# A change to a kernel

A Trainium2 kernel in raw Bass. Each change is traced through the code before it is run; then its result is given, and at the end why.

## The inputs

From the reference program:

~~~python
D_MODEL = 1024
BATCH = 1
SEQ = 256
DEPTH = 2
CONV_CH = D_MODEL // 2
CONV_WIDTH = 31
SB_HEADS = 8
SB_HEAD_DIM = 64
SB_WIDTH = SB_HEADS * SB_HEAD_DIM
Q_BLOCK = 128
EV_IN = 2 * CONV_CH + 3 * SB_WIDTH
EV_OUT_IN = CONV_CH + SB_WIDTH
LRU_WIDTH = D_MODEL
LRU_BLOCKS = 8
LRU_BLOCK_SIZE = LRU_WIDTH // LRU_BLOCKS
LRU_CONV_WIDTH = 4
LRU_C = 8.0
N_GROUPS = 4
EXPERTS_PER_GROUP = 4
N_EXPERTS = N_GROUPS * EXPERTS_PER_GROUP
TOP_K = 2
GROUP_SCORE_K = 2
D_FF_EXPERT = 512
MOE_BLOCK = 128
N_EVEN = (DEPTH + 1) // 2
N_ODD = DEPTH // 2
EPS = 1e-6
HEAD_DIM = 64
D_ATTN = 512
N_ATTN_HEADS = D_ATTN // HEAD_DIM
D_SGU = 512
N_SGU_GROUPS = 4
SGU_GROUP_DIM = D_SGU // N_SGU_GROUPS
CHUNK = 128
D_MIX = D_ATTN + D_SGU
D_IN = 3 * D_ATTN + 2 * D_SGU
D_FF = 2816
DILATED_PATTERNS = ((128, 1), (512, 4), (2048, 16))
ROPE_THETA = 500000.0
ROPE_DIM = HEAD_DIM // 4
NEG_INF = -1e30
_first_inputs = second_inputs
_narrow_inputs = second_inputs
_drawn_inputs = setup_inputs
def setup_inputs(seed=0):
    out = dict(first_inputs(seed))
    for name, value in second_inputs(seed + 1).items():
        if name != "x":
            out[name + "_2"] = value
    return out
def setup_inputs(seed=0):
    import zlib
    import numpy as np
    out = dict(_drawn_inputs(seed))
    spreads = {}
    factors = {'od_rg_b': 8.0, 'od_ig_b': 3.741}
    for name, (base, spread) in spreads.items():
        noise = np.random.default_rng([zlib.crc32(name.encode()), seed]).standard_normal(out[name].shape)
        drawn = base * np.exp(spread * noise) if base else spread * noise
        out[name] = __import__('jax').numpy.asarray(drawn.astype(out[name].dtype))
    for name, factor in factors.items():
        out[name] = (out[name] * factor).astype(out[name].dtype)
    return out
~~~

## The kernel

This version passes the check below. Parts that the changes do not touch are left out, as marked.

~~~python
from contextlib import ExitStack
import numpy as np
import concourse.bass as bass
from concourse import mybir
F32 = mybir.dt.float32
F32R = mybir.dt.float32r
ALU = mybir.AluOpType
ACT = mybir.ActivationFunctionType
X = mybir.AxisListType.X
T = 256
D = 1024
KC = D // 128
NE = 16
DFF = 2816
EPS = 1e-6
CAP = 128
NRAW = 3
MARKS = []
SHARE = 0.25
SIDE = (1, 1, 0, 1, 1, 2, 1, 1)
NPAIR = 3
GRAN = 2048
NEG = -1e30
SHAPES = {
# ... lines 25 to 28 left out
    "od_rg_w": (1, 8, 128, 128), "od_rg_b": (1, D), "od_ig_w": (1, 8, 128, 128), "od_ig_b": (1, D),
    "od_lam": (1, D), "od_out_w": (1, D, D), "router_w": (D, NE), "router_b": (NE,),
    "ex_w1": (2, NE, D, 512), "ex_w3": (2, NE, D, 512), "ex_w2": (2, NE, 512, D),
    "norm_ffn1_2": (2, D), "ffn1_w_gate_2": (2, D, DFF), "ffn1_w_up_2": (2, D, DFF),
    "ffn1_w_down_2": (2, DFF, D), "norm_mix_2": (2, D), "w_in_2": (2, D, 2560),
    "sgu_ln_g_2": (2, 512), "sgu_ln_b_2": (2, 512), "sgu_w_2": (2, 4, 128, 128), "sgu_b_2": (2, 4, 128),
    "out_norm_attn_2": (2, 512), "out_norm_sgu_2": (2, 512), "w_out_2": (2, D, D),
    "norm_ffn2_2": (2, D), "ffn2_w_gate_2": (2, D, DFF), "ffn2_w_up_2": (2, D, DFF),
    "ffn2_w_down_2": (2, DFF, D), "final_norm_2": (D,),
}
def constants():
    p = np.arange(128)[:, None]
    f = np.arange(128)[None, :]
    out = {
        "ident": p == f,
        "ones": np.ones((128, 128)),
        "minushalf": np.full((128, 16), -0.5),
        "eps": np.full((128, 1), EPS),
        "ntri": -(p >= f).astype(np.float32),
        "nones": -np.ones((128, 128)),
        "below": p < f,
        "iota": np.broadcast_to(f, (128, 128)),
        "negdiag": np.where(p < f, 0.0, NEG),
    }
    cnt, neg = [], []
    for th in range(2):
        q = th * 128 + p
        k = np.arange(T)[None, :]
        n = (np.abs(q - k) <= 64).astype(np.float32) + ((q - k) % 4 == 0) + ((q - k) % 16 == 0)
        cnt.append(n)
        neg.append(np.where(n > 0, 0.0, NEG))
    out["cnt"] = np.concatenate(cnt, 1)
    out["neg"] = np.concatenate(neg, 1)
    inv = np.float32(500000.0) ** (-np.arange(0, 16, 2, dtype=np.float32) / np.float32(16))
    ang = np.concatenate([(th * 128 + p).astype(np.float32) * inv[None, :] for th in range(2)], 1)
    out["cos"] = np.cos(ang.astype(np.float32))
    out["sin"] = np.sin(ang.astype(np.float32))
    i = np.arange(4)[:, None]
    j = np.arange(4)[None, :]
    out["first"] = np.broadcast_to((j < i).astype(np.float32).reshape(1, 16), (128, 16))
    return {n: np.ascontiguousarray(a, dtype=np.float32) for n, a in out.items()}
EVEN_AT = ((5, 0), (3, 0), (3, 0), (4, 0), (0, 1), (0, 0), (2, 0), (1, 2), (1, 0), (4, 2), (0, 0), (1, 0), (1, 1), (1, 0),
           (4, 2), (31, 2), (0, 1))
EVEN_MODS = ((0, 2), (0, 3), (0, 4), (0, 5), (1, 0), (1, 1))
SUMMED = ((0, 0), (0, 1))
ODD_MODS = ((1, 2), (1, 3), (1, 4), (1, 5))
def weight_plan():
    plan = []
    def by_cols(name, idx, rows, c0, n, split=True):
        kg = min(GRAN // n, rows // 128)
        for r in range(0, rows // 128, kg):
            plan.append(((name, idx, r * 128, c0), split, kg, n))
    def by_rows(name, idx, r0, k):
        kg = min(2, k)
        for r in range(0, k, kg):
            plan.append(((name, idx, r0 + r * 128, 0), True, kg, D))
    def mod(l, v):
        for half in range(2):
            by_cols("mod_w", (l,), D, v * D + half * 512, 512, False)
    def square(name, idx, c0=0, n=2):
        for half in range(n):
            by_cols(name, idx, D, c0 + half * 512, 512)
    def feed(groups):
        for i, g in enumerate(groups):
            (w1, w3, c0, n), _ = g
            by_cols(*w1, D, c0, n)
            by_cols(*w3, D, c0, n)
            if i:
                by_rows(*groups[i - 1][1])
        by_rows(*groups[-1][1])
    def moe(l):
        for e in range(NE):
            by_cols("ex_w1", (l, e), D, 0, 512)
            if 0 < e < NE - 1:
                by_rows("ex_w2", (l, e - 1), 0, 4)
            by_cols("ex_w3", (l, e), D, 0, 512)
        by_rows("ex_w2", (l, NE - 2), 0, 4)
        by_rows("ex_w2", (l, NE - 1), 0, 4)
    def ffn(l, pre):
        feed([(((pre + "_w_gate_2", (l,)), (pre + "_w_up_2", (l,)), g * 512, 512 if g < 5 else 256),
               (pre + "_w_down_2", (l,), g * 512, 4 if g < 5 else 2)) for g in range(6)])
    mod(0, 0)
    mod(0, 1)
    square("ev_in_w", (0,), 0, 5)
    for l, v in EVEN_MODS:
        mod(l, v)
    square("ev_out_w", (0,))
    moe(0)
    square("od_in_w", (0,), D, 2)
    square("od_in_w", (0,), 0, 2)
    plan.append((("gates",), True, 16, 128))
    for l, v in ODD_MODS:
        mod(l, v)
    square("od_out_w", (0,))
    moe(1)
    for l in range(2):
        ffn(l, "ffn1")
        for half in (0, 1, 4, 2, 3):
            by_cols("w_in_2", (l,), D, half * 512, 512)
        for r in (512, 0):
            for half in range(2):
                plan.append((("w_out_2", (l,), r, half * 512), True, 4, 512))
        ffn(l, "ffn2")
    return plan
class Queue:
    def __init__(self, name, chained):
        self.name, self.chained = name, chained
        self.items, self.sem, self.n, self.last = [], None, 0, None
    def stage(self, sem):
        self.sem, self.n = sem, 0
    def add(self, fn, waits, signal=True, chain=None):
        waits = list(waits)
        if (self.chained if chain is None else chain) and self.last is not None:
            waits.append(self.last)
        tok = None
        if signal:
            self.n += 1
            tok = (self.sem, self.n)
            self.last = tok
        self.items.append((fn, waits, self.sem if signal else None, 1))
        return tok
    def enter(self, flag, tok, sem):
        self.items.append(("if", flag, [tok, self.last], None))
        self.kept = (self.sem, self.n, self.last)
        self.sem, self.n, self.last = sem, 0, None
    def leave(self):
        self.items.append((None, [self.last], None, 0))
        self.items.append(("end", None, None, None))
        self.sem, self.n, self.last = self.kept
    def add_dma(self, fn, waits, sem, value):
        self.items.append((fn, list(waits), sem, 16))
        return (sem, value)
    def emit(self, eng):
        self.run(eng, iter(self.items), {})
    def run(self, eng, items, seen):
        def wait(waits):
            for w in waits:
                if w is None:
                    continue
                s, v = w
                if seen.get(id(s), 0) < v:
                    eng.wait_ge(s, v)
                    seen[id(s)] = v
        for item in items:
            if item[0] == "end":
                return
            if item[0] == "if":
                wait(item[2])
                flag = eng.value_load(item[1])
                with eng.If(flag):
                    self.run(eng, items, dict(seen))
                continue
            fn, waits, sem, inc = item
            wait(waits)
            if fn is None:
                continue
            ins = fn(eng)
            if sem is not None:
                ins.then_inc(sem, inc)
class Bank:
    def __init__(self, t):
        self.t, self.free = t, []
class Granule:
    def __init__(self):
        self.free = self.raw = self.tok = None
def program(nc, A, out, stop=None):
    ctx = ExitStack()
    with ctx:
        base = [(nc.sbuf_base + 63) // 64 * 64]
        def sb(name, *shape, dt=F32, at=None):
            where = base[0] if at is None else at
            t = nc.alloc_sbuf_tensor_at(name, [128, *shape], dt, offset=where)
            if at is None:
                base[0] += (4 * int(np.prod(shape)) + 63) // 64 * 64
            return t
        def sem(name):
            return ctx.enter_context(nc.semaphore(name))
        PE, AC, VE, PO, SP = Queue("pe", False), Queue("act", True), Queue("dve", True), Queue("pool", True), Queue("sp", False)
        def stage(name):
            MARKS.append((name, PE.mm))
            for q in (PE, AC, VE, PO):
                q.stage(sem(f"s_{q.name}_{name}"))
        PE.mm = PE.inside = 0
        def pe(fn, *w, sig=False):
            PE.mm += PE.inside == 0
            return PE.add(fn, w, signal=sig)
        def ac(fn, *w):
            return AC.add(fn, w)
        def ve(fn, *w, chain=None):
            return VE.add(fn, w, chain=chain)
        def po(fn, *w):
            return PO.add(fn, w)
        def mm(o, lhsT, rhs, start, stop, *w, sig=False):
            return pe(lambda e: e.matmul(o, lhsT, rhs, start=start, stop=stop, skip_group_check=True), *w, sig=sig)
        def mm3(o, L, R, start, stop, *w, sig=False):
            mm(o, L[0], R[0], start, False, *w)
            mm(o, L[0], R[1], False, False)
            return mm(o, L[1], R[0], False, stop, sig=sig)
        def tr(o, i, *w, sig=False):
            return pe(lambda e: e.transpose(o, i, ident), *w, sig=sig)
        def act(o, i, func, *w, **kw):
            return ac(lambda e: e.activation(o, i, func, **kw), *w)
        def tt(o, a, b, op, *w, chain=None):
            return ve(lambda e: e.tensor_tensor(o, a, b, op), *w, chain=chain)
        def ts(o, a, s1, s2, op0, op1, *w, chain=None):
            if s2 is None:
                return ve(lambda e: e.tensor_scalar(o, a, s1, None, op0), *w, chain=chain)
            return ve(lambda e: e.tensor_scalar(o, a, s1, s2, op0, op1), *w, chain=chain)
        def stt(o, a, s, b, op0, op1, *w, chain=None):
            return ve(lambda e: e.scalar_tensor_tensor(out=o, in0=a, scalar=s, in1=b, op0=op0, op1=op1), *w, chain=chain)
        def red(o, i, op, *w):
            return ve(lambda e: e.tensor_reduce(o, i, X, op), *w)
        def recip(o, i, *w):
            return ve(lambda e: e.reciprocal(o, i), *w)
        def vcopy(o, i, *w):
            return ve(lambda e: e.tensor_copy(o, i), *w)
        def bc(ap, n, axis=1):
            a = ap.unsqueeze(axis)
            shape = list(a.shape)
            shape[axis] = n
            return a.to_broadcast(shape)
        consts = {n: a.shape[1] for n, a in constants().items()}
        cst = sb("cst", sum(consts.values()))
        C, at = {}, 0
# ... lines 253 to 260 left out
        catT = [sb(f"catT{i}", KC, T, dt=F32R) for i in "hl"]
        uT = [sb(f"uT{i}", 2, 4, T, dt=F32R, at=at + 8192 * n) for n, i in enumerate("hl")]
        acc = sb("acc", 2, D)
        gbc = sb("gbc", 2, D)
# ... lines 265 to 278 left out
        def over(name, where, *shape):
            return sb(name, *shape, dt=F32R, at=arena_at + 4 * where)
        htok = [over(f"htok{i}", 2048 * n, 2, D) for n, i in enumerate("hl")]
        xg = [[x[:, :, 0:2 * CAP] for x in hT], [over(f"xg{i}", 4096 + 2048 * n, KC, 2 * CAP) for n, i in enumerate("hl")]]
        ug = [x[:, 0:2, :].rearrange("p a b -> p (a b)")[:, 0:4 * CAP].rearrange("p (f c) -> p f c", f=4) for x in catT]
        yg = [x[:, 4:8, :].rearrange("p a b -> p (a b)") for x in catT]
        G = [over(f"G{i}", 8192 + 4 * CAP * i, 2, 2 * CAP) for i in range(2)]
        GT = [over(f"GT{i}", 12288 + 256 * i, 2, 128) for i in range(3)]
# ... lines 287 to 292 left out
        banks = [Bank(ctx.enter_context(nc.psum_tensor(f"bank{i}", [128, 512], F32))) for i in range(8)]
        def region(at, *shape):
            n = int(np.prod(shape))
            a = arena[:, at:at + n]
            if len(shape) == 1:
                return a
            names = "abcd"[:len(shape)]
            return a.rearrange(f"p ({' '.join(names)}) -> p {' '.join(names)}", **dict(zip(names, shape)))
# ... lines 301 to 309 left out
        def row_tile(k, parts):
            at = 0
            for src in parts:
                n = src.shape[0]
                AC.add_dma(lambda e, at=at, n=n, src=src: e.dma_start(rows[at:at + n, k, :], src), [], s_rows, 0)
                row_tile.n += 16
                at += n
            return at
        row_tile.n = 0
        def flat(name):
            a = A[name]
            k = len(a.shape)
            if k == 1:
                return a.rearrange("(k p) -> k p", p=128)
            if k == 2:
                return a.rearrange("a (k p) -> (a k) p", p=128)
            return a.rearrange("a b (k p) -> (a b k) p", p=128)
# ... lines 327 to 337 left out
        def source(key):
            name, idx, r0, c0 = key
            w = A[name]
            for i in idx:
                w = w[i]
            return w[r0:, c0:]
        def shape_of(t, k, n):
            return t[:, 0:k * n].rearrange("p (k n) -> p k n", k=k)
# ... lines 346 to 374 left out
        def summed(key):
            return key[0] == "mod_w" and key[2] > 0 and (key[1][0], key[3] // D) in SUMMED
# ... lines 377 to 411 left out
        def advance():
            while issue() or convert():
                pass
# ... lines 415 to 423 left out
            def release(tok):
                g.free = [tok]
                if not g.split:
                    raw_free[i] = [tok]
            g.release = release
            return g
        def weight(name, idx, rows, c0, n):
            kg = min(GRAN // n, rows // 128)
            for r in range(0, rows // 128, kg):
                yield r, take_weight(name, idx, r * 128, c0)
        turns = {}
        def bank(*among):
            key = among
            i = turns.get(key, 0)
            turns[key] = i + 1
            return banks[among[i % len(among)]]
        def take(b):
            w, b.free = b.free, []
            return w
        def free(b, *toks):
            b.free = b.free + [t for t in toks if t is not None]
        def pair(t, *idx):
            return [x[idx] for x in t]
        def tok_major(src, name, idx, c0, bs, *waits, rows=D):
            ws = [take(b) for b in bs]
            K = rows // 128
            for r, g in weight(name, idx, rows, c0, 512):
                for th, b in enumerate(bs):
                    for c in range(g.k):
                        t = mm3(b.t[:, :], [x[:, r + c, th * 128:(th + 1) * 128] for x in src],
                                [x[:, c, :] for x in g.views], r + c == 0, r + c == K - 1,
                                *g.tok, *waits, *ws[th], sig=c == g.k - 1)
                    bs[th].done = t
                g.release(t)
            return [b.done for b in bs]
        def chan_major(src, name, idx, c0, n, bs, *waits):
            ws = [take(b) for b in bs]
            for r, g in weight(name, idx, D, c0, n):
                for f in range(n // 128):
                    o = bs[f // 2].t[:, (f % 2) * T:(f % 2 + 1) * T]
                    for c in range(g.k):
                        t = mm3(o, [x[:, c, f * 128:(f + 1) * 128] for x in g.views], [x[:, r + c, :] for x in src],
                                r + c == 0 and f % 2 == 0, r + c == KC - 1,
                                *g.tok, *waits, *ws[f // 2], sig=c == g.k - 1)
                    bs[f // 2].done = t
                g.release(t)
            return [b.done for b in bs]
        def split(dst, src, *w):
            a = act(dst[0], src, ACT.Copy, *w)
            return tt(dst[1], src, dst[0].bitcast(F32), ALU.subtract, a)
        state = {"x": [t_x, t_x], "xq": {(th, nh): t_x for th in range(2) for nh in range(2)}, "hT": None, "cat": []}
        def rstd(at, n, of, *w):
            t = ts(small[:, at:at + n], small[:, at:at + n], 1.0 / of, EPS, ALU.mult, ALU.add, *w)
            return po(lambda e: e.tensor_tensor(small[:, at + n:at + 2 * n], small[:, at:at + n], C["minushalf"][:, 0:n],
                                                ALU.pow), t, t_cst)
        def x_rms(sq):
            for nh in range(2):
                for th in range(2):
                    h5 = slice(nh * 512, nh * 512 + 512)
                    a = act(sq[:, th, h5], xres[:, th, h5], ACT.Square, state["xq"][th, nh], state["arena"],
                            accum_out=small[:, 2 * th + nh:2 * th + nh + 1])
            t = red(small[:, 4:6], small[:, 0:4].rearrange("p (t n) -> p t n", t=2), ALU.add, a)
            return rstd(4, 2, D, t), a
        def turn_x(scale):
            for c in range(KC):
                b = bank(0, 1, 2, 3)
# ... lines 490 to 499 left out
            return r
        def norm_T(scale, shift, *waits, pairs=True):
            xn = region(12288, 2, D)
            r, _ = x_rms(xn)
# ... lines 504 to 509 left out
            for c in range(KC):
# ... lines 511 to 515 left out
                if shift is None:
                    hi, lo = pair(hT, slice(None), c)
                    a = act(hi, b.t[:, 0:T], ACT.Copy, t, *waits, *state.get("hT_free", []), scale=scale[:, c:c + 1])
                    e = stt(lo, b.t[:, 0:T], scale[:, c:c + 1], hi.bitcast(F32), ALU.mult, ALU.subtract, a)
                elif c % 2:
                    e = act(o, b.t[:, 0:T], ACT.Identity, t, *waits, scale=scale[:, c:c + 1], bias=shift[:, c:c + 1])
                else:
                    e = ts(o, b.t[:, 0:T], scale[:, c:c + 1], shift[:, c:c + 1], ALU.mult, ALU.add, t, *waits)
                    e0 = e
                free(b, e)
# ... lines 526 to 551 left out
        class Mods:
            def __init__(self, vectors, bs):
                self.todo = [(l, v, half) for l, v in vectors for half in range(2)]
                self.bs, self.n, self.turns, self.tok = bs, 0, None, {}
# ... lines 556 to 573 left out
            def half(self):
# ... lines 575 to 607 left out
                self.n += 1
            def fill(self, n):
                for _ in range(min(n, len(self.todo))):
                    self.half()
            def finish(self):
                self.fill(99)
                self.turn()
        gn = [0, 0]
        def residual(name, idx, gate, *waits):
            done = []
            for nh in range(2):
                bs = [bank(4, 5, 6, 7) for _ in range(2)]
                tb = tok_major(catT, name, idx, nh * 512, bs, *waits)
                for th in range(2):
                    b, t = bs[th], tb[th]
                    o = xres[:, th, nh * 512:(nh + 1) * 512]
                    if gate is None:
                        t2 = tt(o, b.t[:, :], o, ALU.add, t)
                        free(b, t2)
                    else:
                        tmp = acc[:, th, nh * 512:(nh + 1) * 512]
                        t2 = tt(tmp, b.t[:, :], gate[:, nh * 512:(nh + 1) * 512], ALU.mult, t)
                        free(b, t2)
                        t2 = tt(o, o, tmp, ALU.add)
                    state["xq"][th, nh] = t2
                    done.append(t2)
            state["x"] = [done[-1]]
            state["cat_free"] = [t]
            return done[-1]
        class Feed:
            def __init__(self):
                self.pending, self.n, self.last_u = None, 0, {}
# ... lines 640 to 678 left out
            def finish(self):
                self.down()
        feed = Feed()
        def moe(l, k):
# ... lines 683 to 700 left out
            S = lambda at, n: small[:, 64 + at:64 + at + n]
# ... lines 702 to 813 left out
            def rows_times(name, e, b, between, *waits):
                w = take(b)
                for r, g in weight(name, (l, e), D, 0, 512):
                    for c in range(g.k):
                        t = mm3(b.t[0:CAP, :], [x[:, r + c, e % 2 * CAP:(e % 2 + 1) * CAP] for x in xg[e // 2 % 2]], [x[:, c, :] for x in g.views],
                                r + c == 0, r + c == KC - 1, *g.tok, *waits, *w, sig=c == g.k - 1)
                    g.release(t)
                    if r == 0:
                        between()
                return t
            def turn_hidden(e, bC=bC):
                w = take(bC)
                uf = got["uf", e][0]
                for f in range(4):
                    t = pe(lambda q, f=f: q.transpose(bC.t[:, f * CAP:(f + 1) * CAP], uf[0:CAP, f * 128:(f + 1) * 128],
                                                      ident[0:CAP, 0:CAP]), *w, got["uf", e][1], sig=f == 3)
                hi, lo = (x[:, :, :].rearrange("p f c -> p (f c)") for x in ug)
                a = act(hi, bC.t[:, 0:4 * CAP], ACT.Copy, t, *(state["cat_free"] if e == 0 else []))
                v = tt(lo, bC.t[:, 0:4 * CAP], hi.bitcast(F32), ALU.subtract, a)
                free(bC, v)
                got["u", e] = v
# ... lines 835 to 852 left out
            def scatter(e):
                for i in range(4):
                    th, nh = i % 2, i // 2
                    b = banks[4 + i]
                    w = take(b) if e == 0 else []
                    gt = GT[e % 3][0:CAP, th, :]
                    for n in range(2):
                        t = mm(b.t[:, :], gt, yg[n][0:CAP, nh * 512:(nh + 1) * 512], e == 0 and n == 0, e == NE - 1 and n == 1,
                               got["y", e], got["GT", e], *w, sig=n == 1)
                    b.done = t
                got["scattered", e] = t
# ... lines 864 to 875 left out
                def between():
                    if e // 2 + 1 < NE // 2:
                        gather(e // 2 + 1, e % 2, (bC, bD))
# ... lines 879 to 922 left out
            def fetch(i, name, e, r, k, n):
                used[i] += 16
                src = A[name][l, e, r:r + 128 * k, :].rearrange("(k p) n -> p k n", p=128)
                dst = shape_of(buf[i], k, n)
                return dst, AC.add_dma(lambda q: q.dma_start(dst, src), buf_free[i], s_w[i], used[i])
# ... lines 928 to 959 left out
        def ffn(l, pre):
            def evac(th, nh, b, t):
                o = xres[:, th, nh * 512:(nh + 1) * 512]
                t = stt(o, b.t[:, :], 0.5, o, ALU.mult, ALU.add, t)
                state["xq"][th, nh] = t
                state["x"] = [t]
                return t
            for g in range(6):
                nf = 4 if g < 5 else 2
                feed.group((pre + "_w_gate_2", (l,)), (pre + "_w_up_2", (l,)), (pre + "_w_down_2", (l,), g * 512),
                           g * 512, nf, g == 0, g == 5, evac if g == 5 else None)
            feed.finish()
        mods = Mods(((0, 0), (0, 1)), (banks[0], banks[1]))
        mods.fill(1)
        t_cols = []
        for k in range(4):
# ... lines 976 to 981 left out
        AC.add_dma(lambda e: e.dma_start(xres[:, :, :], A["x"].rearrange("a (t p) d -> p (a t) d", p=128)),
                         [], s_x, 16)
        mods.finish()
        norm_T(modc[:, 0, 1, :], modc[:, 0, 0, :], mods.tok[0, 1], mods.tok[0, 0])
        for dst, src in ((qkg[:, 0, :], A["ev_q_g"][0, :]), (qkg[:, 1, :], A["ev_k_g"][0, :]),
                         (rb[:, :], A["router_b"])):
# ... lines 988 to 999 left out
        L = region(7296, 6, 512)
        sq = region(10368, 1024)
        W = region(2176, 2, 512)
        t_pad = po(lambda e: e.memset(upad[:, :, 0:30], 0.0), state["arena"])
        ab = [banks[4], banks[5]]
        ta = chan_major(hT, "ev_in_w", (0,), 0, 512, ab, *state["hT"])
# ... lines 1006 to 1014 left out
        def taps():
            for k in range(31):
                for c in range(4):
                    if k == 0:
                        cur[c] = ts(u[:, c, :], upad[:, c, 0:T], c_dw[:, 0, c:c + 1], c_dwb[:, c:c + 1], ALU.mult, ALU.add,
                                    t_u, t_pad, t_cols, chain=False)
                    else:
                        cur[c] = stt(u[:, c, :], upad[:, c, k:k + T], c_dw[:, k, c:c + 1], u[:, c, :], ALU.mult, ALU.add,
                                     cur[c], chain=False)
                yield
        cur, tap = {}, taps()
        def conv(n):
            for _ in range(n):
                next(tap, None)
        mods = Mods(EVEN_MODS, (banks[6], banks[7]))
        todo = iter(EVEN_AT)
        def between():
            taps_, halves = next(todo)
            mods.fill(halves)
            conv(taps_)
        between()
        tq = {}
        for n, (name, dst) in enumerate((("q", qs), ("k", ks), ("v", vs))):
            bs = [bank(0, 1, 2, 3) for _ in range(2)]
            tb = tok_major(hT, "ev_in_w", (0,), 1024 + n * 512, bs)
# ... lines 1040 to 1044 left out
        between()
        ts(qkg[:, 0, :], qkg[:, 0, :], 0.125, None, ALU.mult, None, t_bc)
        for name, dst, g in (("q", qs, 0), ("k", ks, 1)):
            hv = dst[:, :, :].rearrange("p t (h d) -> p (t h) d", d=64)
            sv = sq.rearrange("p (h d) -> p h d", d=64)
            tt(sv, hv, hv, ALU.mult, tq[name, 1])
            t = red(small[:, 32:48], sv, ALU.add)
            t = act(small[:, 32:48], small[:, 32:48], ACT.Sqrt, t, scale=1.0 / 64, bias=eps)
            between()
            recip(small[:, 48:64], small[:, 32:48], t)
            tt(hv, hv, bc(small[:, 48:64], 64, 2), ALU.mult)
            t = tt(hv, hv, bc(qkg[:, g, :], 16), ALU.mult)
            dT = (qT, kT)[g]
            for pr in range(2):
# ... lines 1059 to 1070 left out
        for par in range(2):
            r = slice(64 * par, 64 * par + 64)
            for j in range(2):
                b = banks[3 * par + j]
# ... lines 1075 to 1083 left out
        def diag(ap, j):
            if j == 2:
                return ap.rearrange("p (m q) -> p m q", q=128)
            return ap.rearrange("p (m n q) -> p m n q", m=2, q=128)[:, :, 0, :]
        def off(ap):
            return ap.rearrange("p (m n q) -> p m n q", m=2, q=128)[:, :, 1, :]
# ... lines 1090 to 1092 left out
        for i in range(6):
            par, j = i // 3, i % 3
            t = act(L[:, i, :], banks[i].t[:, :], ACT.Abs, tz[par, j])
            t = act(L[:, i, :], L[:, i, :], ACT.Exp, scale=-1.0)
            ta6[i] = act(L[:, i, :], L[:, i, :], ACT.Ln, bias=1.0)
        for i in range(6):
# ... lines 1099 to 1102 left out
            d = diag(L[:, i, :], j)
            tl[i] = tt(d, d, bc(C["below"], d.shape[1]), ALU.mult)
        tR = {}
        for par in range(2):
            for j in (2, 0, 1):
                i = 3 * par + j
                tR[i] = mm(banks[i].t[:, :], C["ntri"], L[:, i, :], False, True, tl[i], tl[3 * par + 2], sig=True)
                if j < 2:
                    tR[i] = mm(off(banks[i].t[:, :]), C["nones"],
                               L[:, 3 * par + 2, j * 256:(j + 1) * 256].rearrange("p (m q) -> p m q", q=128),
                               False, True, tl[3 * par + 2], sig=True)
# ... lines 1114 to 1116 left out
        for i in (2, 0, 1, 5, 3, 4):
            j = i % 3
            d = diag(L[:, i, :], j)
            t = tt(d, diag(banks[i].t[:, :], j), bc(C["negdiag"], d.shape[1]), ALU.add, t_tri)
            if j < 2:
                act(off(L[:, i, :]), off(banks[i].t[:, :]), ACT.Exp, t)
# ... lines 1123 to 1125 left out
        for ch in range(4):
# ... lines 1127 to 1130 left out
            for par in range(2):
                h = 2 * ch + par
                r = slice(64 * par, 64 * par + 64)
                i0, i2 = 3 * par + ch // 2, 3 * par + 2
                mm(b.t[r, c0:c0 + T], vs[:, 0, h * 64:(h + 1) * 64], L[:, i0, (ch % 2) * T:(ch % 2 + 1) * T],
# ... lines 1136 to 1138 left out
            if ch % 2:
                bv = b.t[:, :].rearrange("p (a n) -> p a n", a=2)
                hi, lo = pair(catT, slice(None), slice(3 + ch, 5 + ch))
                a = act(hi, bv, ACT.Copy, t)
                t_o = tt(lo, bv, hi.bitcast(F32), ALU.subtract, a)
# ... lines 1144 to 1146 left out
        w = take(b)
        conv_done = list(cur.values())
        for c in range(4):
            t = mm(b.t[:, 0:T], ones, u[:, c, :], c == 0, c == 3, cur[3], *w, sig=c == 3)
        t = stt(u, bc(b.t[:, 0:T], 4), -1.0 / 512, u, ALU.mult, ALU.add, t)
        free(b, t)
        t = act(region(2176, 4, T), u, ACT.Square, t)
# ... lines 1154 to 1156 left out
        for c in range(4):
            t = mm(b.t[:, 0:T], ones, region(2176, 4, T)[:, c, :], c == 0, c == 3, t, *w, sig=c == 3)
        t = act(sq[:, 0:T], b.t[:, 0:T], ACT.Sqrt, t, scale=1.0 / 512, bias=eps)
        free(b, t)
        recip(sq[:, 0:T], sq[:, 0:T], t)
        t = tt(u, u, bc(sq[:, 0:T], 4), ALU.mult)
        for c in range(4):
            t_c = act(u[:, c, :], u[:, c, :], ACT.Silu, t, scale=c2["ln_g"][:, c:c + 1], bias=c2["ln_b"][:, c:c + 1])
        t_c = split(pair(catT, slice(None), slice(0, 4)), u, t_c)
        state["arena"] = t_c
        mods.finish()
        t = residual("ev_out_w", (0,), gbc[:, 0, :], t_c, t_o, mods.tok[0, 2])
        state["gbc", 0] = [t]
        norm_T(modc[:, 0, 3, :], modc[:, 0, 2, :], mods.tok[0, 3], mods.tok[0, 4], pairs=False)
        stage("moe0")
        if stop != "even":
# ... lines 1173 to 1175 left out
        if stop not in ("even", "moe0"):
            xb = region(0, 8, 259)
            xc = region(2080, 8, T)
            rr = region(4128, 8, T)
            ii = region(6176, 8, T)
            tn = region(8224, 8, T)
            gy = region(10272, 8, T)
            N8 = lambda i: lnc[:, 8 * i:8 * i + 8]
            lam = c2["lam"]
            t = act(N8(0), lam, ACT.Abs, t_cols)
            t = act(N8(0), N8(0), ACT.Exp, scale=-1.0)
            ts(N8(1), N8(0), 2.0, None, ALU.add, None, t)
            recip(N8(1), N8(1))
            tt(N8(1), N8(1), N8(0), ALU.mult)
            tt(N8(2), N8(1), N8(1), ALU.mult)
            ts(N8(3), N8(2), 1.0 / 19, None, ALU.mult, None)
            for k in range(17, 1, -2):
                stt(N8(3), N8(3), 1.0 / k, N8(2), ALU.add, ALU.mult)
            ts(N8(3), N8(3), 1.0, -16.0, ALU.add, ALU.mult)
            tt(N8(3), N8(3), N8(1), ALU.mult)
            ts(N8(4), lam, 0.0, 8.0, ALU.min, ALU.mult)
            t_c8 = tt(N8(3), N8(3), N8(4), ALU.add)
            c8 = N8(3)
            t_pad = po(lambda e: e.memset(xb[:, :, 0:3], 0.0), state["arena"])
            tx = []
            for half in range(2):
                bs = [bank(4, 5, 6, 7) for _ in range(2)]
                tb = chan_major(hT, "od_in_w", (0,), D + half * 512, 512, bs, *state["hT"])
                for i, b in enumerate(bs):
                    ch = half * 4 + 2 * i
                    a = act(xb[:, ch:ch + 2, 3:259], b.t[:, :].rearrange("p (a n) -> p a n", a=2), ACT.Copy, tb[i],
                            state["arena"])
                    free(b, a)
                    tx += [a, a]
            cur = {}
            for half in range(2):
                for k in range(4):
                    for ch in range(half * 4, half * 4 + 4):
                        sc = c2["cw"][:, k * 8 + ch:k * 8 + ch + 1]
                        if k == 0:
                            cur[ch] = ts(xc[:, ch, :], xb[:, ch, 0:T], sc, c2["cb"][:, ch:ch + 1], ALU.mult, ALU.add,
                                         tx[ch], t_pad, chain=False)
                        else:
                            cur[ch] = stt(xc[:, ch, :], xb[:, ch, k:k + T], sc, xc[:, ch, :], ALU.mult, ALU.add,
                                          cur[ch], chain=False)
            for half in range(2):
                bs = [bank(4, 5, 6, 7) for _ in range(2)]
                tb = chan_major(hT, "od_in_w", (0,), half * 512, 512, bs)
                for i, b in enumerate(bs):
                    ch = half * 4 + 2 * i
                    a = act(gy[:, ch:ch + 2, :], b.t[:, :].rearrange("p (a n) -> p a n", a=2), ACT.Gelu_apprx_tanh, tb[i])
                    free(b, a)
            state["hT_free"] = [tb[1]]
            mods = Mods(ODD_MODS, (banks[6], banks[7]))
            txc = [split(pair(catT, slice(None), slice(4 * i, 4 * i + 4)), xc[:, 4 * i:4 * i + 4, :], cur[4 * i + 3],
                         *state["cat_free"]) for i in range(2)]
            g = take_weight("gates")
            for ch in range(8):
                for n, (dst, bias) in enumerate(((rr, "rgb"), (ii, "igb"))):
                    b = bank(0, 1, 2, 3)
                    t = mm3(b.t[:, 0:T], [x[:, 8 * n + ch, :] for x in g.views], [x[:, ch, :] for x in catT], True, True,
                            *g.tok, txc[ch // 4], *take(b), sig=True)
                    a = act(dst[:, ch, :], b.t[:, 0:T], ACT.Sigmoid, t, bias=c2[bias][:, ch:ch + 1])
                    free(b, a)
            g.release(t)
            t_xc = t
            mods.fill(2)
            for half in range(2):
                h4 = slice(half * 4, half * 4 + 4)
                t = tt(rr[:, h4, :], rr[:, h4, :], bc(c8[:, h4], T, 2), ALU.mult, a, t_c8)
                mods.fill(1)
                act(tn[:, h4, :], rr[:, h4, :], ACT.Tanh, t, scale=-1.0)
                t_a = act(rr[:, h4, :], rr[:, h4, :], ACT.Exp)
                xb8 = xb[:, :, 0:T]
                ts(xb8[:, h4, :], tn[:, h4, :], 1.0, None, ALU.add, None, t_a)
                recip(xb8[:, h4, :], xb8[:, h4, :])
                t = tt(tn[:, h4, :], tn[:, h4, :], xb8[:, h4, :], ALU.mult)
                t_s = act(tn[:, h4, :], tn[:, h4, :], ACT.Sqrt, t, scale=2.0)
                mods.fill(1)
                tt(ii[:, h4, :], ii[:, h4, :], xc[:, h4, :], ALU.mult)
                tt(ii[:, h4, :], ii[:, h4, :], tn[:, h4, :], ALU.mult, t_s)
                for ch in range(half * 4, half * 4 + 4):
                    ve(lambda e, ch=ch: e.tensor_tensor_scan(tn[:, ch, :], rr[:, ch, :], ii[:, ch, :], 0.0, ALU.mult, ALU.add))
                t = tt(gy[:, h4, :], gy[:, h4, :], tn[:, h4, :], ALU.mult)
                t = split(pair(catT, slice(None), h4), gy[:, h4, :], t, t_xc)
            state["arena"] = t
            mods.finish()
            residual("od_out_w", (0,), gbc[:, 0, :], t, mods.tok[1, 2])
            norm_T(modc[:, 1, 3, :], modc[:, 1, 2, :], pairs=False)
            stage("moe1")
        if stop not in ("even", "moe0", "odd"):
            moe(1, 1)
        def mixer2(l, t_rms):
            u_ = region(0, 2, 512)
            g_ = region(1024, 2, 512)
            q = region(2048, 2, 512)
            k = region(3072, 2, 512)
            v = region(4096, 2, 512)
            qT = region(5120, 4, T)
            kT = region(6144, 4, T)
            Px = region(7168, 4, 512)
            PT = region(9216, 4, 512)
            o_ = region(11264, 2, 512)
            lng, lnb = acc[:, 0, 0:512], acc[:, 0, 512:1024]
            wsT = acc[:, 1, 0:512].rearrange("p (g t) -> p g t", g=4)
            wsr = acc[:, 1, 512:1024].rearrange("p (g t) -> p g t", g=4)
            s_l = sem(f"s_sgu{l}")
            wx = [*state["x"], state["arena"]]
            AC.add_dma(lambda e: e.dma_start(lng, A["sgu_ln_g_2"][l, :].partition_broadcast(128)), wx, s_l, 0)
            AC.add_dma(lambda e: e.dma_start(lnb, A["sgu_ln_b_2"][l, :].partition_broadcast(128)), wx, s_l, 0)
            AC.add_dma(lambda e: e.dma_start(wsr, A["sgu_w_2"][l].rearrange("g t s -> t g s")), wx, s_l, 0)
            t_l = (s_l, 48)
            tq = {}
            small_at = 64
            def proj(n, dst, func, *among):
                bs = [banks[i] for i in among]
                ws = [take(b) for b in bs]
                for r, g in weight("w_in_2", (l,), D, n * 512, 512):
                    for th, b in enumerate(bs):
                        for c in range(g.k):
                            t = mm3(b.t[:, :], [x[:, r + c, th * 128:(th + 1) * 128] for x in hT],
                                    [x[:, c, :] for x in g.views], r + c == 0, r + c == KC - 1,
                                    *g.tok, *state["hT"], *ws[th], sig=c == g.k - 1)
                        b.done = t
                    g.release(t)
                    if r:
                        for th, b in enumerate(bs):
                            tq[n, th] = act(dst[:, th, :], b.t[:, :], func, b.done, t_rms, state["arena"],
                                            scale=small[:, 6 + th:7 + th])
                            free(b, tq[n, th])
                        state["hT_free"] = [t]
# ... lines 1307 to 1316 left out
            free(b, t_ws)
            cs = [bc(C[n].rearrange("p (t f) -> p t f", t=2), 8, 2) for n in ("cos", "sin")]
            pg = proj(4, g_, ACT.Gelu, 2, 3)
            for n, dst, dT in ((0, q, qT), (1, k, kT)):
                hv = dst.rearrange("p t (h d) -> p t h d", d=64)
                x1, x2 = hv[:, :, :, 0:8], hv[:, :, :, 8:16]
                R = [region(7168 + i * 128, 2, 8, 8) for i in range(4)]
# ... lines 1324 to 1344 left out
            def scores(n):
                th, par, j = jobs[n]
                r = slice(64 * par, 64 * par + 64)
                b = bank(0, 1)
                w = take(b)
                for m in range(2):
                    t = mm(b.t[:, m * T:(m + 1) * T], qT[r, 2 * j + m, th * 128:(th + 1) * 128], kT[r, 2 * j + m, :],
                           m == 0, m == 1, t_qk, *w, sig=m == 1)
                tz[n] = (b, t)
            tp_ = {}
            def soft(n):
                th, par, j = jobs[n]
                b, t = tz[n]
                P = Px[:, n % 4, :].rearrange("p (m k) -> p m k", m=2)
                neg = bc(C["neg"][:, th * T:(th + 1) * T], 2)
                cnt = bc(C["cnt"][:, th * T:(th + 1) * T], 2)
                t = stt(P, b.t[:, :].rearrange("p (m k) -> p m k", m=2), 0.125, neg, ALU.mult, ALU.add, t, tt4.get(n % 4))
                free(b, t)
                nn = nm[:, 2 * n:2 * n + 2]
                t = ve(lambda e: e.tensor_reduce(nn, P, X, ALU.max, negate=True))
                for m in range(2):
                    t = act(P[:, m, :], P[:, m, :], ACT.Exp, t, bias=nn[:, m:m + 1])
                tp_[n] = (t, P, cnt)
            def weigh(n):
                t, P, cnt = tp_[n]
                t = tt(P, P, cnt, ALU.mult, t)
                red(den[:, 2 * n:2 * n + 2], P, ALU.add)
                tp_[n] = t
# ... lines 1373 to 1375 left out
            def side():
                pv_ = proj(2, v, ACT.Copy, 2, 3)
                pu_ = proj(3, u_, ACT.Gelu, 2, 3)
                red(small[:, 96:98], g_, ALU.add, tq[4, 1])
                ts(small[:, 96:98], small[:, 96:98], -1.0 / 512, None, ALU.mult, None)
                for th in range(2):
                    t = ts(g_[:, th, :], g_[:, th, :], small[:, 96 + th:97 + th], None, ALU.add, None)
                yield next(pv_)
                for th in range(2):
# ... lines 1385 to 1387 left out
                for th in range(2):
                    ts(g_[:, th, :], g_[:, th, :], small[:, 102 + th:103 + th], None, ALU.mult, None, r)
                tt(g_, g_, bc(lng, 2), ALU.mult, t_l)
                t_g = tt(g_, g_, bc(lnb, 2), ALU.add)
                yield next(pu_)
                yield next(pu_)
                for th in range(2):
# ... lines 1395 to 1399 left out
                    for g in range(4):
                        s_ = slice(g * 128, (g + 1) * 128)
                        t2 = stt(u_[:, th, s_], b.t[:, s_], c2["sgub"][:, l * 4 + g:l * 4 + g + 1], u_[:, th, s_],
                                 ALU.add, ALU.mult, t, tq[3, th])
# ... lines 1404 to 1414 left out
            def turnP(n):
                b = bank(6, 7)
                w = take(b)
                P = Px[:, n % 4, :]
                for i in range(4):
                    t = tr(b.t[:, i * 128:(i + 1) * 128], P[:, i * 128:(i + 1) * 128], tp_[n], *w, sig=True)
                tt4[n % 4] = t
                t = act(PT[:, n % 4, :], b.t[:, :], ACT.Copy, t, tpv.get(n % 4))
                free(b, t)
                tpt[n] = t
# ... lines 1425 to 1439 left out
            def rms_half(src, at, sq, t):
                for th in range(2):
                    t = act(sq[:, th, :], src[:, th, :], ACT.Square, t, accum_out=small[:, at + th:at + th + 1])
                return rstd(at, 2, 512, t)
            def turn_half(src, part, t_n, among):
                col = c2[("attn", "sgu")[part]]
                for cc in range(4):
# ... lines 1447 to 1451 left out
                    g = col[:, l * 4 + cc:l * 4 + cc + 1]
                    hi, lo = pair(catT, slice(None), 4 * part + cc)
                    a = act(hi, b.t[:, 0:T], ACT.Copy, tp, *state["cat_free"], scale=g)
                    e = stt(lo, b.t[:, 0:T], g, hi.bitcast(F32), ALU.mult, ALU.subtract, a)
                    free(b, e)
# ... lines 1457 to 1493 left out
            pv(7)
            t_den = recip(den, den)
            for th in range(2):
                for par in range(2):
                    o4 = o_[:, th, :].rearrange("p (c two d) -> p c two d", two=2, d=64)[:, :, par, :]
                    b4 = ob[th].t[:, :].rearrange("p (c two d) -> p c two d", two=2, d=64)[:, :, par, :]
                    dd = den[:, 8 * th + 4 * par:8 * th + 4 * par + 4]
                    t = tt(o4, b4, bc(dd, 64, 2), ALU.mult, t_den, tpv[th, "all"])
                free(ob[th], t)
            state["arena"], t_cat[0] = turn_half(o_, 0, t, (6, 7))
# ... lines 1504 to 1509 left out
        if stop is None or stop not in order:
# ... lines 1511 to 1531 left out
        if stop is not None:
            SP.add_dma(lambda e: e.dma_start(dst, xres[:, :, :]), state["x"], s_out, 16)
            SP.items.append((None, [(s_out, 16)], None, 0))
        else:
            fin = region(0, D)
# ... lines 1537 to 1540 left out
            for th in range(2):
                t = stt(xn[:, th, :], xres[:, th, :], small[:, 6 + th:7 + th], fin, ALU.mult, ALU.mult, r, td)
                SP.add_dma(lambda e, th=th: e.dma_start(dst[:, th, :], xn[:, th, :]), [t], s_out, 16)
            SP.items.append((None, [(s_out, 32)], None, 0))
        block = ctx.enter_context(nc.Block())
        @block.sync
        def _(eng):
            SP.emit(eng)
        @block.gpsimd
        def _(eng):
            PO.emit(eng)
        @block.scalar
        def _(eng):
            AC.emit(eng)
        @block.vector
        def _(eng):
            VE.emit(eng)
        @block.tensor
        def _(eng):
            PE.emit(eng)
def build(nc, stop=None):
    A = {}
    for n, shape in SHAPES.items():
        A[n] = nc.dram_tensor(f"in_{n}", shape, F32, kind="ExternalInput").ap()
    k = constants()
    width = sum(a.shape[1] for a in k.values())
    A["constants"] = nc.dram_tensor("in_constants", (128, width), F32, kind="ExternalInput").ap()
    out = nc.dram_tensor("out_0", (1, T, D), F32, kind="ExternalOutput").ap()
    program(nc, A, out, stop)
def kernel(**inputs):
    import concourse.bacc as bacc
    from concourse.bass_utils import run_bass_kernel_spmd
    nc = bacc.Bacc("TRN2", target_bir_lowering=False, num_devices=1)
    build(nc)
    arrays = {f"in_{n}": np.ascontiguousarray(inputs[n]) for n in SHAPES}
    arrays["in_constants"] = np.concatenate(list(constants().values()), axis=1)
    r = run_bass_kernel_spmd(nc, [arrays], core_ids=[0])
    return r.results[0]["out_0"]
~~~

## The check

Each version is built for the chip and then run in the instruction-level simulator with its race detector on. The run must end, and the outputs must be finite and agree with the reference within bounds. A version can fail by a data race, a semaphore race, a deadlock, NaN or inf, wrong values, a read of memory that it has not written, or a refusal by the build. The simulator fills memory that was never written with NaN and refuses most reads of bytes that still belong to an earlier tile. The race detector takes semaphore waits and drains, with what follows from them, as order. Queue order serves between TensorE's matmuls and transposes, except in the row-tile case below; on another engine it does not order a compute instruction's write after an earlier compute instruction's read, whatever the distance. It also counts as data races, when nothing orders them, two engines on one PSUM bank and 32-partition quadrant, reads included; two matmuls from different row tiles of one tiling mode into one bank and quadrant; and two Pool instructions in which different Q7 cores both read or both write the same 16 partitions, the cores being counted from each operand's start partition. A wait on an engine's compute instruction covers its earlier compute instructions. Most reads of SBUF or PSUM bytes last written under another tensor's name are refused, padding included.

## Change 1, to the kernel above

~~~diff
--- before.py
+++ after.py
@@ -71,6 +71,7 @@
            (4, 2), (31, 2), (0, 1))
 EVEN_MODS = ((0, 2), (0, 3), (0, 4), (0, 5), (1, 0), (1, 1))
 SUMMED = ((0, 0), (0, 1))
+ODD_AT = (2, 2, 1, 1, 1)
 ODD_MODS = ((1, 2), (1, 3), (1, 4), (1, 5))
 def weight_plan():
     plan = []
@@ -1239,25 +1240,30 @@
                     free(b, a)
             g.release(t)
             t_xc = t
-            mods.fill(2)
-            for half in range(2):
-                h4 = slice(half * 4, half * 4 + 4)
-                t = tt(rr[:, h4, :], rr[:, h4, :], bc(c8[:, h4], T, 2), ALU.mult, a, t_c8)
-                mods.fill(1)
-                act(tn[:, h4, :], rr[:, h4, :], ACT.Tanh, t, scale=-1.0)
+            xb8 = xb[:, :, 0:T]
+            halves = [slice(0, 4), slice(4, 8)]
+            mods.fill(ODD_AT[0])
+            t = [tt(rr[:, h4, :], rr[:, h4, :], bc(c8[:, h4], T, 2), ALU.mult, a, t_c8) for h4 in halves]
+            t_th = [act(tn[:, h4, :], rr[:, h4, :], ACT.Tanh, t[i], scale=-1.0) for i, h4 in enumerate(halves)]
+            for i, h4 in enumerate(halves):
                 t_a = act(rr[:, h4, :], rr[:, h4, :], ACT.Exp)
-                xb8 = xb[:, :, 0:T]
-                ts(xb8[:, h4, :], tn[:, h4, :], 1.0, None, ALU.add, None, t_a)
-                recip(xb8[:, h4, :], xb8[:, h4, :])
-                t = tt(tn[:, h4, :], tn[:, h4, :], xb8[:, h4, :], ALU.mult)
-                t_s = act(tn[:, h4, :], tn[:, h4, :], ACT.Sqrt, t, scale=2.0)
-                mods.fill(1)
+            t_p = [po(lambda e, h4=h4: e.tensor_scalar(xb8[:, h4, :], tn[:, h4, :], 1.0, -1.0, ALU.add, ALU.pow), t_th[i],
+                      cur[4 * i + 3])
+                   for i, h4 in enumerate(halves)]
+            for h4 in halves:
                 tt(ii[:, h4, :], ii[:, h4, :], xc[:, h4, :], ALU.mult)
-                tt(ii[:, h4, :], ii[:, h4, :], tn[:, h4, :], ALU.mult, t_s)
-                for ch in range(half * 4, half * 4 + 4):
-                    ve(lambda e, ch=ch: e.tensor_tensor_scan(tn[:, ch, :], rr[:, ch, :], ii[:, ch, :], 0.0, ALU.mult, ALU.add))
+            mods.fill(ODD_AT[1])
+            t = [tt(tn[:, h4, :], tn[:, h4, :], xb8[:, h4, :], ALU.mult, t_p[i]) for i, h4 in enumerate(halves)]
+            mods.fill(ODD_AT[2])
+            t_s = [act(tn[:, h4, :], tn[:, h4, :], ACT.Sqrt, t[i], scale=2.0) for i, h4 in enumerate(halves)]
+            for i, h4 in enumerate(halves):
+                tt(ii[:, h4, :], ii[:, h4, :], tn[:, h4, :], ALU.mult, t_s[i])
+                for ch in range(4 * i, 4 * i + 4):
+                    ve(lambda e, ch=ch: e.tensor_tensor_scan(tn[:, ch, :], rr[:, ch, :], ii[:, ch, :], 0.0, ALU.mult, ALU.add),
+                       t_a)
                 t = tt(gy[:, h4, :], gy[:, h4, :], tn[:, h4, :], ALU.mult)
                 t = split(pair(catT, slice(None), h4), gy[:, h4, :], t, t_xc)
+                mods.fill(ODD_AT[3 + i])
             state["arena"] = t
             mods.finish()
             residual("od_out_w", (0,), gbc[:, 0, :], t, mods.tok[1, 2])
~~~

### Trace

1. Hunks in order.
   - Hunk 1 adds the tuple `ODD_AT = (2, 2, 1, 1, 1)`, which only sets `mods.fill` counts.
   - Hunk 2 rewrites the gate arithmetic of the odd layer. The per-half loop becomes separate passes over `halves = [slice(0, 4), slice(4, 8)]`.
   - Both Tanh now precede both Exp. The add and reciprocal on `xb8` move from Vector to one Pool `tensor_scalar` with add and pow.
   - `ii*xc` moves earlier, the scan gains a wait on `t_a`, and the fills move. Buffers touched include `rr`, `tn`, `xb`, `ii`, `xc`, `gy`, `catT`, and banks 6 and 7 through `mods`.

2. Fill counts. `ODD_MODS` has 4 vectors, so `todo` holds 8 halves. The old code took 2 + 2·(1+1) = 6 and `finish` took 2.
   - The new code takes 2, 2, 1, then 1 and 1 inside the loop (indices 3+0 and 3+1), which makes 7, and `finish` takes 1.
   - `weight_plan` lists the gates, then all of `ODD_MODS`, then `od_out_w`. No other `take_weight` call stands between the fills, so the consumption order equals the plan. The body of `half` is partly left out and is not guessed at. The last index, `ODD_AT[4]`, exists.

3. Scaling by `c8`. Two Vector `tt` write `rr[:, 0:4]` and `rr[:, 4:8]`, waiting on `a` and `t_c8`.
   - `a` is the last Sigmoid (ch 7, `igb`). The Activation queue is chained and a wait covers earlier instructions, so all of `rr` and `ii` has landed. `mods.fill` does not rebind this scope's `a`.

4. Tanh and Exp. `t_th[0]` reads `rr` half 0 after `t[0]`, and `t_th[1]` reads half 1 after `t[1]`. Exp then overwrites `rr` in place without an explicit wait.
   - Could Exp run over Tanh's read of `rr`? `ac` passes through `AC.add`, which appends `self.last`. Exp half 0 therefore waits for `t_th[1]`, and through it for both products. The write after read is ordered by a semaphore, not just by the queue.
   - After the loop `t_a` is the token of Exp half 1, which covers Exp half 0.

5. Pool operation, operands. It is `tensor_scalar(xb8[:, h4, :], tn[:, h4, :], 1.0, -1.0, ALU.add, ALU.pow)`.
   - Both operands are SBUF arena regions, so the rule that GpSimd cannot touch PSUM is kept. Each has shape 128 × 4 × 256, with row step 259 on the output and 256 on the input. The argument order matches the `ts` helper.
   - `pow` already runs on Pool in `rstd`, there with a tensor exponent. The Trainium skill does not say whether the scalar form is restricted, and no printed line shows a refusal.
   - Value: `rr` holds log a ≤ 0, so Tanh with scale −1 lies in [0, 1]. The base lies in [1, 2], and power −1 is finite and equals the old reciprocal.

6. Pool operation, write after read on `xb`. The convolution taps read `xb[:, ch, k:k + T]` on Vector with `chain=False`, and Pool now overwrites columns 0 to 255 of these rows. Is every tap of the half finished?
   - Half 0 waits on `cur[3]`, the token of tap k=3, ch 3. All 16 taps of channels 0 to 3 are issued before it, since `half` is the outer loop. The semaphore value counts one increment per Vector instruction, so reaching that count covers the others.
   - Half 1 waits on `cur[7]`, which is the last of the 32. Half 0's Pool write stays in rows 0 to 3, and half 1's taps read only rows 4 to 7. Row 3 ends at 4·259 = 1036, where row 4 starts. There is no overlap.
   - Write after write against the Activation copies into `xb` closes because the first taps waited on `tx[ch]`. The Pool memset of columns 0 to 2 was waited on through `t_pad`, and Pool is chained too.

7. Pool operation, read of `tn`. It waits on `t_th[i]`, the writer. The two Pool instructions cover the same 128 partitions from the same start, so each Q7 core keeps its own 16. Chaining additionally puts a wait between them, which meets the skill's warning that consecutive Pool instructions are no barrier.

8. Vector `ii*xc`. `ii` came from Sigmoid, already waited for through `a`. `xc` came from the taps. This precedes the Pool wait and touches neither `tn` nor `xb`. `txc` splits only read `xc`, and nothing here writes it.

9. Vector product `tn*xb8`, in place on `tn`. It waits on `t_p[i]`, which follows Pool's write of `xb8`, Pool's read of `tn`, and through `t_th[i]` the Tanh write. Half 0 needs `t_p[0]` and half 1 `t_p[1]`. Every wait names a token made earlier in the code, so no cycle can form: Pool waits on Activation, which waits on Vector products issued ahead of this one.

10. Sqrt and the last loop. Both Sqrt wait on `t[0]` and `t[1]`, while `t` is still the list. Only afterwards does `t = tt(gy...)` rebind it.
    - For i=0: `ii*tn` waits on `t_s[0]`. Scans ch 0 to 3 write `tn` and read `rr` and `ii`, with `t_a` named.
    - Does the scan overwrite `tn` while `ii*tn` still reads it? Vector is chained, so a semaphore wait separates them. For i=1 the channels are 4 to 7, and the same holds with `t_s[1]`.
    - The `ts(..., t_a)` that disappeared carried the Exp wait. It is restored by the scan's `t_a`, and also by `t_s`, later on the chained Activation queue.

11. `gy` and `catT`. `gy` was written by Gelu before the Sigmoids, covered by `a`. `split` writes `catT[:, h4]` waiting on the product and on `t_xc`, the last gates matmul, so no matmul still reads `catT`. Its low part waits on the Activation copy.

12. Hand-over. `state["arena"] = t` is the half 1 low split on Vector. That Vector instruction follows both `t_p` waits, so a later arena writer ordered behind it is also behind Pool's accesses to `xb` and `tn`. `residual` receives the same `t` as its token, not a list, since the loop rebinds it before use.

13. PSUM. The new lines use no bank directly. The fills keep banks 6 and 7, and the gates used 0 to 3. `residual` draws from 4 to 7 only after `mods.finish()`, and its bank `take` remains.

14. Weighing. No race, cycle or changed value follows from the printed lines. The riskiest new access is Pool's overwrite of `xb`, which the convolution taps read on Vector. `cur[4 * i + 3]` closes it, and `t_p[i]` closes the return path. What remains is the acceptance of `pow` in Pool's scalar form and the partly unseen `half`. The forecast is that the version passes.

Verdict before the run: it passes the check (chance of passing: 88 in 100).

### Result

The version was refused by the build.

~~~text
AssertionError: tensor_scalar on nc.gpsimd: op0=add and op1=pow must each be one of bypass, add, subtract, mult, max, min, is_equal, is_gt, is_ge, is_le, is_lt, the Pool engine's TENSOR_SCALAR op set (neuron-cc: NCC_IXCG966 "Instruction engine check failed (Pool)"; a bit-vector op pair is a Vector-engine-only form there, NCC_IBIR766). not_equal and the bit-vector ops run on nc.vector.tensor_scalar; divide, pow, mod and abs_max on neither engine's tensor_scalar
  line 1557, in _: PO.emit(eng)
  line 163, in emit: self.run(eng, iter(self.items), {})
  line 186, in run: ins = fn(eng)
  line 1250, in <lambda>: t_p = [po(lambda e, h4=h4: e.tensor_scalar(xb8[:, h4, :], tn[:, h4, :], 1.0, -1.0, ALU.add, ALU.pow), t_th[i],
~~~

## Trying a fix

The message refuses `tensor_scalar` on Pool: `op0=add` is in the listed set, `op1=pow` is not, and `pow` is barred from Vector's `tensor_scalar` too. Line 1250, the `t_p` line that the change adds, is the call; lines 1557, 163 and 186 are the emission of the Pool queue. Step 5 left this acceptance open and took comfort from `rstd`, but `rstd` uses `pow` in a `tensor_tensor`, a different instruction. No other printed Pool call is a `tensor_scalar`. A repair must give 1 / (`tn` + 1) on Pool from accepted forms: an add of 1.0, then a `tensor_tensor` `pow` with a tensor of -1. `C["nones"]` holds -1 and broadcasts as `c8` does. Returning the reciprocal to Vector would undo the move.

~~~diff
--- before.py
+++ after.py
@@ -1248,7 +1248,9 @@
             for i, h4 in enumerate(halves):
                 t_a = act(rr[:, h4, :], rr[:, h4, :], ACT.Exp)
-            t_p = [po(lambda e, h4=h4: e.tensor_scalar(xb8[:, h4, :], tn[:, h4, :], 1.0, -1.0, ALU.add, ALU.pow), t_th[i],
-                      cur[4 * i + 3])
-                   for i, h4 in enumerate(halves)]
+            t_p = []
+            for i, h4 in enumerate(halves):
+                po(lambda e, h4=h4: e.tensor_scalar(xb8[:, h4, :], tn[:, h4, :], 1.0, None, ALU.add), t_th[i], cur[4 * i + 3])
+                t_p.append(po(lambda e, h4=h4: e.tensor_tensor(xb8[:, h4, :], xb8[:, h4, :], bc(C["nones"][:, 0:4], T, 2),
+                                                               ALU.pow), t_cst))
             for h4 in halves:
                 tt(ii[:, h4, :], ii[:, h4, :], xc[:, h4, :], ALU.mult)
~~~

Pool now gets an `add` from the listed set and the `tensor_tensor` `pow` that `rstd` already uses. The chained Pool queue makes the power wait for its sum, and `t_p[i]` names the power, so Vector still waits for the final value. Base values near 1 to 2 stay finite. Risks are the broadcast exponent on Pool and refusals on the Activation, Vector or TensorE queues, which are emitted after Pool and were not reached. Chance of passing: 86 in 100.

The patched version passed the check.

The run confirms the form: Pool takes the add as a `tensor_scalar` and the power as a `tensor_tensor` with a broadcast exponent, and the values stay within bounds, though the patched version was not run on a chip. The patch cures the fault and keeps the move to Pool, at the price of a second Pool instruction per half. The added `t_cst` puts in no new wait, since `rstd` has already waited on it in the Pool queue; the lines that set `t_cst` and fill `C` are left out.

## Why change 1 failed

The deciding rule comes from the message: on Pool, each op of a `tensor_scalar` has to be in that instruction's own set, whatever a `tensor_tensor` on the same engine takes. Before the change these lines ran on Vector as `ts` with add followed by `recip`, so no `pow` was asked of a `tensor_scalar`. The refusal comes while the queue is emitted, and no wait or buffer is involved.

On a chip. The build refuses this version, so no program exists and nothing reaches a chip.

The trace in hindsight. Step 5 went wrong. It noted that "`pow` already runs on Pool in `rstd`, there with a tensor exponent", then let the scalar form through because "no printed line shows a refusal". It took an op that is legal in one Pool instruction as likely to be legal in another.

The printed code gave a hint, not a proof. `rstd` does its multiply and add with a scalar `ts` on Vector, but sends the power to Pool as a `tensor_tensor` against `C["minushalf"]`, a constant 16 columns wide, although one immediate -0.5 would have served a scalar form. The op set itself is given in the message.

Step 14 named this acceptance as a remaining doubt, yet ranked the overwrite of `xb` as the riskiest access. Steps 6 and 9, which order that overwrite and the product after it, hold: the patched version keeps the waits on `t_th[i]`, `cur[4 * i + 3]` and `t_p[i]`.

To carry over. When a change puts an op into a `tensor_scalar`, check it against the op set of that instruction on that engine; `pow` in a Pool `tensor_tensor` does not show that the scalar form takes it, and a constant tensor kept only as its exponent is a sign that it may not.
